# A change to a kernel

A Trainium2 kernel in Tile. Each change is traced through the code before it is run; then its result is given, and at the end why.

## The inputs

From the reference program:

~~~python
D_MODEL = 2048
BATCH = 1
SEQ = 256
DEPTH = 2
GRID_W = 64
CTX_LEN = 256
EPS = 1e-6
NA_HEADS = 16
NA_HEAD_DIM = 128
NA_WIDTH = NA_HEADS * NA_HEAD_DIM
NA_KH = 8
NA_KW = 16
SSD_HEAD_DIM = 64
SSD_WIDTH = D_MODEL
SSD_HEADS = SSD_WIDTH // SSD_HEAD_DIM
SSD_GROUPS = 8
SSD_HPG = SSD_HEADS // SSD_GROUPS
SSD_STATE = 128
SSD_CONV = 5
SSD_CHUNK = 128
SSD_XBC = SSD_WIDTH + 2 * SSD_GROUPS * SSD_STATE
SC_WIDTH = D_MODEL
SC_CONV = 3
MIX_WIDTH = NA_WIDTH + SSD_WIDTH
COL_Q = 0
COL_GATE_A = COL_Q + NA_WIDTH
COL_Z = COL_GATE_A + NA_WIDTH
COL_K = COL_Z + SSD_WIDTH
COL_V = COL_K + NA_WIDTH
COL_XBC = COL_V + NA_WIDTH
COL_DT = COL_XBC + SSD_XBC
EVEN_IN = COL_DT + 2 * SSD_HEADS
ODD_IN = 4 * SC_WIDTH
N_EVEN = (DEPTH + 1) // 2
N_ODD = DEPTH // 2
kernel_name = 'hybrid_natten_ssd_shortconv_dit'
_drawn_inputs = setup_inputs
def setup_inputs(seed: int = 0) -> dict:
    key = jax.random.key(seed)
    ks = jax.random.split(key, 21)
    nrm = jax.random.normal
    dt0 = jnp.exp(jax.random.uniform(ks[11], (N_EVEN, 2, SSD_HEADS), minval=float(np.log(1e-3)), maxval=float(np.log(1e-1))))
    return {
        'x': nrm(ks[0], (BATCH, SEQ, D_MODEL), jnp.float32),
        'c': nrm(ks[1], (BATCH, D_MODEL), jnp.float32),
        'ctx': nrm(ks[2], (BATCH, CTX_LEN, D_MODEL), jnp.float32),
        'c_ctx': nrm(ks[3], (D_MODEL,), jnp.float32),
        'ada_w': nrm(ks[4], (DEPTH, D_MODEL, 3 * D_MODEL), jnp.float32) * (0.5 * D_MODEL ** -0.5),
        'ada_b': nrm(ks[5], (DEPTH, 3 * D_MODEL), jnp.float32) * 0.02,
        'norm_g': 1.0 + 0.05 * nrm(ks[6], (DEPTH, D_MODEL), jnp.float32),
        'na_ssd_w_in': nrm(ks[7], (N_EVEN, D_MODEL, EVEN_IN), jnp.float32) * D_MODEL ** -0.5,
        'ssd_conv_w': nrm(ks[8], (N_EVEN, SSD_CONV, SSD_XBC), jnp.float32) * SSD_CONV ** -0.5,
        'ssd_conv_b': nrm(ks[9], (N_EVEN, SSD_XBC), jnp.float32) * 0.02,
        'ssd_a_log': jnp.log(jax.random.uniform(ks[10], (N_EVEN, 2, SSD_HEADS), minval=1.0, maxval=16.0)),
        'ssd_dt_bias': dt0 + jnp.log(-jnp.expm1(-dt0)),
        'ssd_d': 1.0 + 0.1 * nrm(ks[12], (N_EVEN, SSD_HEADS), jnp.float32),
        'ssd_norm_g': 1.0 + 0.05 * nrm(ks[13], (N_EVEN, SSD_WIDTH), jnp.float32),
        'q_norm_g': 1.0 + 0.05 * nrm(ks[14], (N_EVEN, NA_HEAD_DIM), jnp.float32),
        'k_norm_g': 1.0 + 0.05 * nrm(ks[15], (N_EVEN, NA_HEAD_DIM), jnp.float32),
        'na_rpb': nrm(ks[16], (N_EVEN, NA_HEADS, 2 * NA_KH - 1, 2 * NA_KW - 1), jnp.float32) * 0.1,
        'na_ssd_w_out': nrm(ks[17], (N_EVEN, MIX_WIDTH, D_MODEL), jnp.float32) * MIX_WIDTH ** -0.5,
        'sc_w_in': nrm(ks[18], (N_ODD, D_MODEL, ODD_IN), jnp.float32) * D_MODEL ** -0.5,
        'sc_conv_w': nrm(ks[19], (N_ODD, SC_CONV, SC_WIDTH), jnp.float32) * SC_CONV ** -0.5,
        'sc_w_out': nrm(ks[20], (N_ODD, SC_WIDTH, D_MODEL), jnp.float32) * SC_WIDTH ** -0.5,
    }
def setup_inputs(seed=0):
    import zlib
    import numpy as np
    out = dict(_drawn_inputs(seed))
    spreads = {}
    factors = {'ctx': 3.036,
     'ssd_conv_b': 8.0,
     'ssd_d': 7.602,
     'ssd_norm_g': 4.706,
     'q_norm_g': 8.0,
     'k_norm_g': 8.0,
     'na_rpb': 64.0}
    for name, (base, spread) in spreads.items():
        noise = np.random.default_rng([zlib.crc32(name.encode()), seed]).standard_normal(out[name].shape)
        drawn = base * np.exp(spread * noise) if base else spread * noise
        out[name] = jnp.asarray(drawn.astype(out[name].dtype))
    for name, factor in factors.items():
        out[name] = (out[name] * factor).astype(out[name].dtype)
    return out
~~~

## The kernel

This version passes the check below. Parts that the changes do not touch are left out, as marked.

~~~python
from collections import defaultdict, deque
from contextlib import ExitStack
import concourse.bass as bass
import concourse.tile as tile
from concourse import mybir
from concourse._compat import with_exitstack
F32 = mybir.dt.float32
F32R = mybir.dt.float32r
AF = mybir.ActivationFunctionType
ALU = mybir.AluOpType
AX = mybir.AxisListType
D = 2048
KB = 16
EPS = 1e-6
COL_Q, COL_G, COL_Z, COL_K, COL_V, COL_X = 0, 2048, 4096, 6144, 8192, 10240
# ... lines 16 to 29 left out
class Plan:
    NAMES = {"PE": "PE", "DVE": "DVE", "Activation": "ACT", "Pool": "POOL", "SP": "SP"}
# ... lines 32 to 34 left out
        self.w, self.r, self.last = defaultdict(float), defaultdict(float), defaultdict(float)
# ... lines 36 to 52 left out
        for _, c in a.ap[1:]:
# ... lines 54 to 79 left out
        return any(a.tensor.name.startswith("bank") for a in aps)
# ... lines 81 to 120 left out
def kernel_body(ctx: ExitStack, tc, x, cx, ada0, w0, adaT, w_in, w_out, sc_in, sc_out, rpb, small, const,
# ... lines 122 to 128 left out
    V, S, G, T, DMA = nc.vector, nc.scalar, nc.gpsimd, nc.tensor, nc.sync
    DMA2 = nc.scalar
    plan = Plan()
    E = plan.add
    def st(shape, tag, dt=F32, name=None):
        return sb.tile(list(shape), dt, tag=tag, name=name or tag, bufs=1)
# ... lines 135 to 137 left out
    NTMP, NHALF, NRAW, NW = 9, 8, 5, 3
    free_t = [st([128, 512], f"tmp{k}") for k in range(NTMP)]
    free_h = [st([128, 256], f"half{k}") for k in range(NHALF)]
    free_b = [pj.tile([128, 512], F32, tag=f"bank{k}", name=f"bank{k}", bufs=1) for k in range(8)]
    free_r = [st([128, 1024], f"raw{k}") for k in range(NRAW)]
    places = [st([128, 2112], f"w{k}", F32R) for k in range(NW)]
    WH = [t[:, :1024] for t in places]
    WL = [t[:, 1024:2048] for t in places]
    shifted = set()
    xrow = [st([128, D], "KT", name="x0")]
    more = [st([128, 1024], "QT", name="rawQ")]
# ... lines 149 to 164 left out
    tmp, half, raw_ = (lambda: take(free_t)), (lambda: take(free_h)), (lambda: take(free_r))
    two = lambda ap: ap.rearrange("p (a b) -> p a b", a=2)
    four = lambda ap: ap.rearrange("p (a b) -> p a b", a=4)
    def mm(o, l, r, start, stop):
        E(T.matmul(o, l, r, start=start, stop=stop, skip_group_check=True))
    def turn(o, i):
        k = i.shape[0]
        E(T.transpose(o, i, ident if k == 128 else ident[:k, :k]))
    urgent, side, back = [], [], []
    got = set()
# ... lines 175 to 177 left out
    def spawn(q, gen, tmps=0, halves=0, late=0):
        q.append(Task(gen, tmps, halves, late))
# ... lines 180 to 205 left out
        _, t, h = task.cond
# ... lines 207 to 210 left out
    def may(task, hor, isurg):
        eng, aps, nb = task.cond
# ... lines 213 to 228 left out
        if eng == "PE":
            if nb:
                rdy = max(rdy, sorted(plan.last[b.tensor.name] for b in free_b)[nb - 1])
            return rdy + (0 if isurg else 800 + task.late) <= now + 100
        if eng == "SP":
            return rdy <= max(t, now) + 200
        return t <= now + hor and rdy <= max(t, now) + 400
# ... lines 236 to 242 stand in the diff
        while again:
            again = False
            for q, hor in HOR[:2] if hold[0] else HOR:
                for task in list(q):
                    if not begin(task):
                        continue
                    if task.cond == "end":
                        sweep(q)
                        continue
                    if may(task, hor, q is urgent):
                        run(q, task)
                        if task.cond == "end":
                            sweep(q)
                        again = True
                        break
                if again:
                    break
    def force(ok, qs=(urgent, side)):
# ... lines 261 to 290 left out
    def banks(n):
        force(lambda: len(free_b) >= n)
        return [take(free_b) for _ in range(n)]
    def bank():
        return take(free_b)
    def give(pool, *bs):
        pool.extend(bs)
    W_ = lambda eng, *aps, nb=0: (eng, aps, nb)
    when = lambda f: ("if", f, 0)
# ... lines 300 to 303 left out
    P_ = lambda n: sm[:, _off[n][0]:_off[n][1]]
    C_ = lambda n: cs_[:, _coff[n][0]:_coff[n][1]]
    ident, strip, mask, mid, mhalf = C_("ident"), C_("strip"), C_("mask"), C_("mid"), C_("mhalf")
    U, ONES, L = strip[:, 0:128], strip[:, 128:256], strip[:, 256:384]
    loads, wq = deque(), deque()
    pos = dict(load=0, split=0, use=0)
    RAW, HL = {}, {}
# ... lines 311 to 321 stand in the diff
            if later and (not loads or (ngem[0] < loads[0][7] and len(RAW) - ngem[0] >= 5 - loads[0][7])):
                kind, key, w, r0, nb, c0, n = later.popleft()
                ngem[0] += 1
            elif loads:
                kind, key, w, r0, nb, c0, n, _ = loads.popleft()
            else:
                return
            raw = raw_()
            v = raw[:, :nb * n].rearrange("p (b c) -> p b c", b=nb)
            if w is ada0 or w is w0 or w is adaT:
                E(DMA.dma_start(raw, w[r0]))
            else:
                E(DMA.dma_start(v, w[r0:r0 + nb * 128, c0:c0 + n].rearrange("(b p) c -> p b c", p=128)))
            RAW[key] = (raw, v)
# ... lines 336 to 341 left out
    free_w, in_use = deque(range(NW)), deque()
    def place():
        in_use.append(free_w.popleft())
        return in_use[-1]
    def split():
        k = pos["split"]
        raw, v = RAW.pop(k)
        nb, n = v.shape[1], v.shape[2]
        w = place()
        if n == 64:
            while lows:
                low_part()
            W = WH[w].rearrange("p (b c) -> p b c", b=nb)
            E(S.copy(W[:, :, :64], v))
            E(V.tensor_tensor(out=W[:, :, 64:], in0=v, in1=W[:, :, :64].bitcast(F32), op=ALU.subtract))
            HL[k] = (W, None)
            pos["split"] += 1
            give_raw(raw)
            issue()
            return
        H, Lo = (places[w][:, 16:1040], places[w][:, 1040:2064]) if k in shifted else (WH[w], WL[w])
        H, Lo = (t[:, :nb * n].rearrange("p (b c) -> p b c", b=nb) for t in (H, Lo))
        E(S.copy(H, v))
        lows.append((k, H, Lo, v, raw))
        pos["split"] += 1
    def low_part():
        k, H, Lo, v, raw = lows.popleft()
        E(V.tensor_tensor(out=Lo, in0=v, in1=H.bitcast(F32), op=ALU.subtract))
        HL[k] = (H, Lo)
        give_raw(raw)
        issue()
# ... lines 373 to 392 stand in the diff
        lows_try()
        while free_w and pos["split"] in RAW:
            if plan.ready([RAW[pos["split"]][1]]) > max(plan.t["PE"], plan.t["ACT"]) + 300:
                return
            split()
            lows_try()
    def use(ahead=0):
        k = pos["use"] + ahead
        while pos["split"] <= k:
            while pos["split"] not in RAW:
                issue()
                if pos["split"] not in RAW:
                    force(lambda: pos["split"] in RAW, (urgent, side, back))
            split()
        while k not in HL:
            low_part()
        splits_try()
        return HL.pop(k)
    def used():
        pos["use"] += 1
        w = in_use.popleft()
        if w is not None:
            free_w.append(w)
        splits_try()
    def q_ada(j, *parts):
        for part in range(2):
# ... lines 419 to 427 left out
        nb = 1024 // nc_
# ... lines 429 to 432 left out
    def give_raw(raw):
        if raw.tensor.name not in once_names and not (started[0] and raw.tensor.name in spare_names):
            free_r.append(raw)
# ... lines 436 to 442 left out
    CX = lambda a: COL_X + a * 512
    CK, CV, CQ, CG = (lambda a: COL_K + a * 512), (lambda a: COL_V + a * 512), (lambda a: a * 512), (lambda a: COL_G + a * 512)
    cpad = st([128, KB, 32], "Btm", name="cpad")
# ... lines 446 to 448 left out
    E(V.scalar_tensor_tensor(out=cth, in0=cth, scalar=1.0, in1=sm[:, 0:32], op0=ALU.add, op1=ALU.mult))
    csil = st([128, 32], "csil")
    E(V.tensor_scalar(out=csil, in0=cth, scalar1=0.5, scalar2=None, op0=ALU.mult))
    E(V.tensor_copy(cpad[:, :, 0], csil[:, 0:16]))
    E(V.tensor_copy(cpad[:, :, 1], csil[:, 16:32]))
    def w_seg(j, *cs):
# ... lines 455 to 466 stand in the diff
    def q_w(j, i):
        key = NAMES[j][i]
        if key == "B":
# ... lines 470 to 511 left out
        for part in (1, 2, 3, 0):
# ... lines 513 to 516 left out
        E(V.tensor_scalar(out=o, in0=s, scalar1=1.0 / n, scalar2=eps, op0=ALU.mult, op1=ALU.add))
        E(G.tensor_tensor(out=o, in0=o, in1=mhalf[:, :w], op=ALU.pow))
    XS = {}
    ssq = st([128, 16], "ssq")
    def x_load(t):
        src = x if t < 2 else cx
        r0 = (t % 2) * 128
        xt = xrow[t] if t < 2 else st([128, D], ("KT", "KL")[t % 2], name=f"x{t}")
        for q in range(0, 4, 2):
            E(DMA.dma_start(xt[:, q * 512:(q + 2) * 512], src[r0:r0 + 128, q * 512:(q + 2) * 512]))
            XS[4 * t + q], XS[4 * t + q + 1] = (xt[:, p * 512:(p + 1) * 512] for p in (q, q + 1))
    x_load(0)
    x_load(1)
    issue()
    bs1 = st([128, 16], "bs1")
# ... lines 532 to 581 stand in the diff
            tt = slice(t * 128, (t + 1) * 128)
            o = ps[t][:, :H.shape[-1]]
            mm(o, actH[:, tt], H, first, False)
            mm(o, actH[:, tt], Lo, False, False)
            mm(o, actL[:, tt], H, False, last)
            pump()
    def mm_ws(ps, actH, actL, H, Lo, n, first, last):
        for b in range(H.shape[-1] // 128):
            bb = slice(b * 128, (b + 1) * 128)
# ... lines 591 to 599 left out
    def chunk(kb0, kind, ps, first, last, lhs=None):
        H, Lo = use()
        nb = H.shape[1]
# ... lines 603 to 612 left out
    def proj(nc_, kind, ps, nxt, leave=False):
        nb = 1024 // nc_
        for kb in range(0, KB, nb):
            if kb + 2 * nb >= KB:
                reserve[0] = nxt
            chunk(kb, kind, ps, kb == 0, kb + nb >= KB)
            if leave:
                free_rows[0] = kb + nb
        reserve[0] = 0
    A0 = st([128, KB, 2], "A0")
# ... lines 623 to 701 stand in the diff
    szf, gtf = sz.rearrange("p a b -> p (a b)"), gt.rearrange("p a b -> p (a b)")
    parK = [szf[:, 0:512], szf[:, 512:1024], gtf[:, 0:512], gtf[:, 512:1024]]
    parV = [Vt[:, t, :] for t in range(4)]
    def part_gen(j, key, t, o, p):
        yield when(lambda: j == 0 or ("part", j - 1, key, t) in got)
        yield W_("ACT" if j == 0 else "DVE", p)
        if j == 0:
            E(S.copy(o, p))
        else:
            E(V.tensor_tensor(out=o, in0=o, in1=p, op=ALU.add))
        give(free_b, p)
        got.add(("part", j, key, t))
    mrow, crow = drt([2, D], "mrow"), drt([2, D], "crow")
# ... lines 715 to 717 left out
    rowt = st([128, 128], "rowt")
    n_back = [0]
    def rows_out(col, dst, n=16):
        yield W_("PE", col, nb=1)
        ps = bank()
        turn(ps[:n, :128], col)
        yield W_("DVE", ps)
        E(V.tensor_copy(rowt[:n, :], ps[:n, :128]))
        give(free_b, ps)
        yield W_("AQ", rowt)
        E(DMA2.dma_start(dst, rowt[:n, :]))
# ... lines 729 to 731 left out
    def load_full():
        for c in range(2):
            full.append(st([128, D], ("KT", "KL")[c], name=f"full{c}"))
            E(DMA.dma_start(full[c], crow[c].partition_broadcast(128)))
    def dot(j, q, c):
        raw = RAW["dot", j, q][0]
        E(V.tensor_tensor_reduce(out=(csb, raw)[c], in0=raw, in1=full[c][:, (q % 2) * 1024:(q % 2) * 1024 + 1024], scale=1.0,
                                 scalar=0.0, op0=ALU.mult, op1=ALU.add, accum_out=part_[:, q // 2, c, q % 2:q % 2 + 1]))
# ... lines 740 to 743 left out
        if c and q == 3:
            k2 = slice(2 * j, 2 * j + 2)
            S_ = S0[:, k2, :]
            E(V.tensor_reduce(out=S_, in_=part_[:, 0:2], axis=AX.X, op=ALU.add))
# ... lines 748 to 755 stand in the diff
                yield W_("SP", crow, csb)
                E(DMA.dma_start(csb, crow[0, h * 1024:(h + 1) * 1024].partition_broadcast(128)))
                for m in blocks:
                    yield when(lambda: ("gem", m, h) in RAW and (n_dot[0] < plan.t["PE"] / 9600.0 - 22 or plan.ready([RAW["gem", m, h][0]]) + 1500 <= plan.t["DVE"]))
                    yield W_("DVE", RAW["gem", m, h][0], csb)
                    raw, _ = RAW.pop(("gem", m, h))
                    ngem[0] -= 1
                    n_dot[0] += 1
                    E(V.tensor_tensor_reduce(out=raw, in0=raw, in1=csb, scale=1.0, scalar=0.0, op0=ALU.mult, op1=ALU.add,
                                             accum_out=gp[:, h, m:m + 1]))
# ... lines 766 to 768 left out
            p2 = lambda lo, n: (gp[:, 0, lo:lo + n], gp[:, 1, lo:lo + n])
# ... lines 770 to 774 left out
            else:
                a, b = p2(0 if q == 0 else 48, 16)
                E(V.tensor_tensor(out=a, in0=a, in1=b, op=ALU.add))
                E(V.tensor_tensor(out=a, in0=a, in1=P_("ab0" if q == 0 else "ab1")[:, 32:48], op=ALU.add))
# ... lines 779 to 789 stand in the diff
            tt = slice(t * 128, (t + 1) * 128)
            mm(ps, hH[kb][:, tt], HLo[0][:, k], first and k == 0, False)
            mm(ps, hL[kb][:, tt], HLo[0][:, k], False, False)
            mm(ps, hH[kb][:, tt], HLo[1][:, k], False, last and k == 1)
            pump()
    xf_, yf_ = xtm.rearrange("p a b -> p (a b)"), yi.rearrange("p a b -> p (a b)")
    parX = [xf_[:, 0:512], xf_[:, 512:1024], yf_[:, 0:512], yf_[:, 512:1024]]
    pars = {"K": parK, "V": parV, "X": parX}
    def kv(j, key, t, HLo):
        ps, = [carry.pop(0)] if j == 7 and carry else banks(1)
        rows_(j, key, t, ps, HLo, j == 0 or key != "K" or t == 3, True)
        spawn(urgent, part_gen(j, key, t, pars[key][t], ps))
    def b_part(j):
        H, Lo = use()
        for k in range(2):
            mm_ws(psB0, hH[2 * j + k], hL[2 * j + k], H[:, k], Lo[:, k], 512, j == 0 and k == 0, j == 7 and k == 1)
        used()
    def x_part(j):
        near[0] = j + 1
        H, Lo = use()
        for b in range(4):
            ps, = banks(1)
            bb = slice(b * 128, (b + 1) * 128)
            for k in range(2):
                kb = 2 * j + k
                mm(ps, H[:, k, bb], hH[kb], k == 0, False)
                mm(ps, H[:, k, bb], hL[kb], False, False)
                mm(ps, Lo[:, k, bb], hH[kb], False, k == 1)
# ... lines 818 to 838 stand in the diff
        E(V.tensor_reduce(out=p2, in_=ps[:, 256:].rearrange("p (b g c) -> p b c g", b=2, c=32)[:, :, 0:2, :],
                          axis=AX.X, op=ALU.add))
        E(V.tensor_tensor(out=p2, in0=p2, in1=bc((P_("ab0") if part else bs1)[:, k2]), op=ALU.add))
# ... lines 842 to 847 stand in the diff
            hfs[kb] = tmp()
            hH[kb] = st([128, 512], f"hH{kb}", F32R, name=f"hH{kb}")
        c = slice(256 * k, 256 * k + 256)
        for o in (hH[kb], hfs[kb]):
            E(S.activation(o[:, c], xnT[kb][:, c], AF.Identity, scale=A0[:, kb, k:k + 1], bias=S0[:, kb, k:k + 1]))
    def h_low(kb):
        hL[kb] = st([128, 512], f"hL{kb}", F32R, name=f"hL{kb}")
        E(V.tensor_tensor(out=hL[kb], in0=hfs[kb], in1=hH[kb].bitcast(F32), op=ALU.subtract))
        give(free_t, hfs.pop(kb))
    def cast(i):
# ... lines 858 to 864 left out
    def block(j):
# ... lines 866 to 869 left out
        box = {}
# ... lines 871 to 881 left out
        if d2:
            dd.update({8: (n + 1, 0, 0), 10: (n + 1, 0, 1), 12: (n + 1, 1, 0), 15: (n + 1, 1, 1)})
        more_ = {10: lambda: h_low(2 * n), 14: lambda: h_low(2 * n + 1)}
        HLo = None
# ... lines 886 to 891 stand in the diff
            first = not (s_ < 3 and carry)
            ps = None
            if key in "KVX":
                ps = carry.pop(0) if not first else bank()
# ... lines 896 to 919 left out
            if s_ in more_:
                more_[s_]()
            if s_ > 12:
                carry.append(ps)
            elif ps is not None:
# ... lines 925 to 939 stand in the diff
        if j == 7:
            static[0] = False
# ... lines 942 to 977 stand in the diff
                    if key == "Q":
                        rows_(j, key, t, psQ[t], HLo, False, j == 7)
                    else:
                        kv(j, key, t, HLo)
# ... lines 982 to 985 left out
    plan.RATE = Plan.RATE
    KT, KL = st([128, 4, 512], "KT", F32R), st([128, 4, 512], "KL", F32R)
    QT, QL = st([128, 4, 256], "QT", F32R), st([128, 4, 256], "QL", F32R)
    cwh = st([128, 160], "cwh")
    E(V.tensor_scalar(out=cwh, in0=P_("cw"), scalar1=0.5, scalar2=None, op0=ALU.mult))
    cbh = st([128, 32], "cbh")
    E(V.tensor_scalar(out=cbh, in0=P_("cb"), scalar1=0.5, scalar2=None, op0=ALU.mult))
    st([128, 48], "scwh")
    gqk = st([128, 1], "gqk")
    E(V.scalar_tensor_tensor(out=gqk, in0=P_("qg"), scalar=float(128 ** -0.5), in1=P_("kg"), op0=ALU.mult, op1=ALU.mult))
# ... lines 996 to 1120 left out
        E(DMA.dma_start(bass.AP(tensor=bf.tensor, offset=bf.offset, ap=[bf.ap[0], [304, 3], [1, 128]]), rpb[hd]))
# ... lines 1122 to 1211 left out
        E(V.tensor_tensor(out=VL, in0=vh, in1=VH.bitcast(F32), op=ALU.subtract))
# ... lines 1213 to 1224 left out
        E(V.tensor_tensor(out=rows4(o), in0=cols4(po[:, :256]), in1=rows4(o), op=ALU.add))
        give(free_b, po)
        E(V.tensor_tensor(out=o, in0=o, in1=gt[:, h, :], op=ALU.mult))
# ... lines 1228 to 1235 left out
        tt, rw = tmp(), half()
# ... lines 1237 to 1252 left out
        E(V.tensor_tensor(out=v4, in0=p4[:, :, :64], in1=v4, op=ALU.add))
        give(free_b, pt)
        E(V.tensor_tensor(out=v4, in0=v4, in1=per(rw[:, :64]), op=ALU.add))
# ... lines 1256 to 1258 left out
        E(S.activation(e, e, AF.Exp, scale=-1.0))
        yield W_("DVE", tt)
        E(V.tensor_scalar(out=s, in0=e, scalar1=2.0, scalar2=None, op0=ALU.add))
        E(V.reciprocal(s, s))
        yield W_("DVE", tt)
        E(V.tensor_tensor(out=s, in0=s, in1=e, op=ALU.mult))
        E(V.tensor_tensor(out=s2, in0=s, in1=s, op=ALU.mult))
        E(V.tensor_scalar(out=e, in0=s2, scalar1=1.0 / 17, scalar2=None, op0=ALU.mult))
# ... lines 1267 to 1270 left out
        E(V.scalar_tensor_tensor(out=e, in0=e, scalar=1.0, in1=s, op0=ALU.add, op1=ALU.mult))
        E(V.tensor_scalar(out=vf, in0=vf, scalar1=0.0, scalar2=None, op0=ALU.max))
        E(V.scalar_tensor_tensor(out=vf, in0=e, scalar=2.0, in1=vf, op0=ALU.mult, op1=ALU.add))
        E(V.scalar_tensor_tensor(out=four(s2m), in0=v4, scalar=-1.0, in1=per(rw[:, 64:128]), op0=ALU.mult, op1=ALU.mult))
# ... lines 1275 to 1287 left out
        t0 = plan.t["PE"]
# ... lines 1289 to 1295 left out
        E(V.tensor_scalar(out=ncs, in0=csl, scalar1=-1.0, scalar2=None, op0=ALU.mult))
# ... lines 1297 to 1300 left out
        E(V.tensor_tensor(out=wl[:, f], in0=wl[:, f], in1=dtm[:, 0, f], op=ALU.mult))
        E(V.tensor_tensor(out=wl[:, b], in0=wl[:, b], in1=dtm[:, 1, b], op=ALU.mult))
        E(V.tensor_tensor(out=wst, in0=wst, in1=dtm[:, 2:4, :], op=ALU.mult))
# ... lines 1304 to 1324 left out
        E(S.activation(acc_, p3, AF.Identity, bias=cbh[:, ch:ch + 1], scale=cwh[:, 64 + ch:64 + ch + 1]))
# ... lines 1326 to 1336 left out
        E(V.scalar_tensor_tensor(out=o, in0=th, scalar=1.0, in1=acc_, op0=ALU.add, op1=ALU.mult))
# ... lines 1338 to 1475 left out
        bc = lambda ap: ap.unsqueeze(1).to_broadcast([128, 2, 128])
# ... lines 1477 to 1521 left out
        py = bank()
# ... lines 1523 to 1543 left out
        E(V.tensor_tensor(out=sqs[0], in0=sqs[0], in1=sqs[1], op=ALU.add))
# ... lines 1545 to 1554 left out
        E(V.tensor_scalar(out=r2, in0=pst[:, 0:2], scalar1=1.0 / 256, scalar2=4 * EPS, op0=ALU.mult, op1=ALU.add))
# ... lines 1556 to 1774 left out
        def high(kb, tt):
            if kb not in hls:
                hls[kb] = st([128, 2, 256], f"hL{kb}", F32R, name=f"h1_{kb}")
                h1[kb] = (hls[kb][:, 0], hls[kb][:, 1])
            E(S.activation(hls[kb][:, 0, tt], late[kb][:, tt], AF.Identity, bias=S1[:, kb:kb + 1], scale=1.0))
# ... lines 1780 to 2110 left out
~~~

## The check

Each version is built for the chip and then run in the instruction-level simulator with its race detector on. The run must end, and the outputs must be finite and agree with the reference within bounds. A version can fail by a data race, a semaphore race, a deadlock, NaN or inf, wrong values, a read of memory that it has not written, or a refusal by the build. The simulator fills memory that was never written with NaN and refuses most reads of bytes that still belong to an earlier tile. Tile gives a tile its slot at its first write; tiles of one tag take their slots in the order in which the code first writes them, while other ready work may be reordered; a deadlock over slots is found when the kernel is built.

## Change 1, to the kernel above

~~~diff
--- before.py
+++ after.py
@@ -236,7 +236,6 @@
     def sweep(q):
         q[:] = [t for t in q if t.cond != "end"]
     hold = [False]
-    halfsplit = []
     def pump():
         splits_try()
         again = True
@@ -311,11 +310,17 @@
     onload = {}
     later = deque()
     DOTS = (3, 4, 5, 6, 7)
-    static = [False]
+    static = [True]
+    gate = [False]
     started = [False]
     ngem = [0]
     def issue():
         while (loads or later) and (free_r or (loads and callable(loads[0]))):
+            if loads and loads[0] is None:
+                if not gate[0]:
+                    return
+                loads.popleft()
+                continue
             if loads and callable(loads[0]):
                 loads.popleft()()
                 continue
@@ -373,20 +378,20 @@
     def lows_try():
         while lows and not hold[0] and plan.ready([lows[0][1]]) <= max(plan.t["PE"], plan.t["DVE"]) + 200:
             low_part()
-    def split_half(b):
+    def cast_half(b):
+        if not b:
+            place()
+            pos["split"] += 1
+        raw, v = RAW[0]
+        E(S.copy(WH[0].rearrange("p (b c) -> p b c", b=2)[:, b], v[:, b]))
+    def low_half0(b):
         raw, v = RAW[0]
         H, Lo = (w[0].rearrange("p (b c) -> p b c", b=2) for w in (WH, WL))
-        E(S.copy(H[:, b], v[:, b]))
-        def rest():
-            E(V.tensor_tensor(out=Lo[:, b], in0=v[:, b], in1=H[:, b].bitcast(F32), op=ALU.subtract))
-            if b:
-                RAW.pop(0)
-                place()
-                HL[0] = (H, Lo)
-                pos["split"] += 1
-                give_raw(raw)
-                issue()
-        halfsplit.append(rest)
+        E(V.tensor_tensor(out=Lo[:, b], in0=v[:, b], in1=H[:, b].bitcast(F32), op=ALU.subtract))
+        if b:
+            RAW.pop(0)
+            give_raw(raw)
+            issue()
     def splits_try():
         if hold[0] or static[0]:
             return
@@ -455,12 +460,14 @@
         for c in cs:
             weight(w0, 4 * j + (CK, CV, CQ, CX).index(c), 2, 0, 512)
     q_ada(0)
-    w_seg(0, CK, CV, CQ)
+    w_seg(0, CK, CV)
+    loads.append(None)
     loads.append(lambda: x_load(2))
+    w_seg(0, CQ)
     loads.append(lambda: x_load(3))
+    w_seg(0, CX)
     loads.append(lambda: E(DMA.dma_start(sm[:, NFIRST:], small[:, NFIRST:])))
     loads.append(lambda: E(DMA.dma_start(cs_[:, CFIRST:], const[:, CFIRST:])))
-    w_seg(0, CX)
     weight(w_in, 0, 2, COL_B, 256)
     q_ada(1)
     NAMES = {j: "KVQXB" if j == 7 else "XVQBK" if j % 2 == 0 else "KVQBX" for j in range(1, 8)}
@@ -532,50 +539,34 @@
     E(V.tensor_scalar(out=bs1, in0=P_("ab0")[:, 16:32], scalar1=1.0, scalar2=None, op0=ALU.add))
     xnT = [st([128, 512], ("Bl", "Cl")[kb] if kb < 2 else f"hL{kb}", name=f"xm{kb}") for kb in range(KB)]
     rx = st([128, 4], "rx")
-    def x_norm(t):
-        yield when(lambda: 4 * t + 3 in XS and (t < 2 or ("h", 0, 0) in got))
-        for q in range(4):
-            xt = XS[4 * t + q]
-            yield W_("ACT" if q % 2 == 0 else "DVE", xt)
-            jk = tmp()
-            if q % 2 == 0:
-                E(S.activation(jk, xt, AF.Square, accum_out=ssq[:, 4 * t + q:4 * t + q + 1]))
-            else:
-                E(V.tensor_tensor_reduce(out=jk, in0=xt, in1=xt, scale=1.0, scalar=0.0, op0=ALU.mult, op1=ALU.add,
-                                         accum_out=ssq[:, 4 * t + q:4 * t + q + 1]))
-            give(free_t, jk)
-        yield W_("DVE", ssq[:, 4 * t:4 * t + 4])
+    def square(t, q, act):
+        xt, jk, o = XS[4 * t + q], tmp(), ssq[:, 4 * t + q:4 * t + q + 1]
+        if act:
+            E(S.activation(jk, xt, AF.Square, accum_out=o))
+        else:
+            E(V.tensor_tensor_reduce(out=jk, in0=xt, in1=xt, scale=1.0, scalar=0.0, op0=ALU.mult, op1=ALU.add, accum_out=o))
+        give(free_t, jk)
+    def factor0(t):
         E(V.tensor_reduce(out=rx[:, t:t + 1], in_=ssq[:, 4 * t:4 * t + 4], axis=AX.X, op=ALU.add))
         rstd(rx[:, t:t + 1], rx[:, t:t + 1], D, EPS, 1)
-        for q in range(4):
-            xt = XS[4 * t + q]
-            yield W_("DVE" if q % 2 else "ACT", rx[:, t:t + 1])
-            if q % 2 == 0:
-                E(S.mul(xt, xt, rx[:, t:t + 1]))
-            else:
-                E(V.tensor_scalar(out=xt, in0=xt, scalar1=rx[:, t:t + 1], scalar2=None, op0=ALU.mult))
-    def x_pair(k2, ts):
-        yield W_("PE", *[XS[4 * t + k2 // 2] for t in ts], nb=1)
-        ps = bank()
-        n = 128 * len(ts)
+    def scale_x(t, q):
+        xt = XS[4 * t + q]
+        if q % 2 == 0:
+            E(S.mul(xt, xt, rx[:, t:t + 1]))
+        else:
+            E(V.tensor_scalar(out=xt, in0=xt, scalar1=rx[:, t:t + 1], scalar2=None, op0=ALU.mult))
+    xcol = lambda t, kb: XS[4 * t + kb // 4][:, (kb % 4) * 128:(kb % 4) * 128 + 128]
+    opened = {}
+    def pair_turn(k2, c):
+        ps = opened[k2, c] = bank()
         for k in range(2):
-            kb = 2 * k2 + k
-            for i, t in enumerate(ts):
-                turn(ps[:, k * n + i * 128:k * n + (i + 1) * 128], XS[4 * t + kb // 4][:, (kb % 4) * 128:(kb % 4) * 128 + 128])
-        yield W_("ACT", ps)
-        o = slice(ts[0] * 128, ts[0] * 128 + n)
-        E(S.copy(xnT[2 * k2][:, o], ps[:, 0:n]))
-        E(V.tensor_copy(xnT[2 * k2 + 1][:, o], ps[:, n:2 * n]))
-        give(free_b, ps)
-        got.update(("xm", t, k2) for t in ts)
-    def x_gen(c):
-        ts = (2 * c, 2 * c + 1)
-        for t in ts:
-            yield from x_norm(t)
-            if c:
-                yield from x_pair(0, (t,))
-        for k2 in range(c, KB // 2):
-            yield from x_pair(k2, ts)
+            for i in range(2):
+                turn(ps[:, k * 256 + i * 128:k * 256 + (i + 1) * 128], xcol(2 * c + i, 2 * k2 + k))
+    def pair_copy(k2, c, k):
+        ps, o = opened[k2, c], slice(256 * c, 256 * c + 256)
+        E((V.tensor_copy if k else S.copy)(xnT[2 * k2 + k][:, o], ps[:, 256 * k:256 * k + 256]))
+        if k:
+            give(free_b, opened.pop((k2, c)))
     hH, hL = [None] * KB, [None] * KB
     def mm_act(ps, actH, actL, H, Lo, first, last):
         for t in range(len(ps)):
@@ -623,79 +614,6 @@
     S0 = st([128, KB, 2], "S0")
     g0 = P_("g0")
     need, near = [0], [0]
-    def ada_gen():
-        bc = lambda ap: ap.unsqueeze(2).to_broadcast([128, 2, 2])
-        for j in range(2):
-            k2 = slice(2 * j, 2 * j + 2)
-            for part, dst in ((0, A0), (1, S0)):
-                ps = None
-                for q in range(4):
-                    key = ("ada", j, part, q)
-                    w_ = 2 if j == 0 else 4
-                    if q % w_ == 0:
-                        ks = [("ada", j, part, q + i) for i in range(w_)]
-                        yield when(lambda: all(k in RAW for k in ks))
-                        yield W_("PE", *[RAW[k][1] for k in ks], nb=0 if ps is not None else 1)
-                    if ps is None:
-                        ps = bank()
-                    raw, v = RAW.pop(key)
-                    for g in range(4):
-                        mm(ps[32 * g:32 * g + 32, :256], cpad[:, 4 * q + g, :], v[:, g, :], q == 0, q == 3)
-                    give_raw(raw)
-                    issue()
-                yield W_("ACT", ps)
-                Rt = half()
-                E(S.copy(Rt, ps[:, :256]))
-                yield W_("PE", Rt)
-                for b in range(2):
-                    turn(ps[:, 256 + b * 128:384 + b * 128], Rt[:, b * 128:(b + 1) * 128])
-                give(free_h, Rt)
-                yield W_("DVE", ps)
-                p2 = dst[:, k2, :]
-                E(V.tensor_reduce(out=p2, in_=ps[:, 256:].rearrange("p (b g c) -> p b c g", b=2, c=32)[:, :, 0:2, :],
-                                  axis=AX.X, op=ALU.add))
-                if part == 0:
-                    E(V.tensor_tensor(out=dst[:, k2, :], in0=p2, in1=bc(bs1[:, k2]), op=ALU.add))
-                    E(V.tensor_tensor(out=dst[:, k2, :], in0=dst[:, k2, :], in1=bc(g0[:, k2]), op=ALU.mult))
-                else:
-                    E(V.tensor_tensor(out=dst[:, k2, :], in0=p2, in1=bc(P_("ab0")[:, k2]), op=ALU.add))
-                give(free_b, ps)
-            for ts in ((0, 1), (2,), (3,)) if j == 0 else ((0, 1, 2, 3),):
-                yield when(lambda: all(("xm", t, j) in got for t in ts))
-                spans = [(k, slice(max(256 * k, 128 * ts[0]), min(256 * k + 256, 128 * ts[-1] + 128)))
-                         for k in range(2) if {2 * k, 2 * k + 1} & set(ts)]
-                o = slice(128 * ts[0], 128 * ts[-1] + 128)
-                for kb in (2 * j, 2 * j + 1):
-                    if j:
-                        yield when(lambda: near[0] >= j or plan.t["DVE"] <= plan.t["PE"] + 600)
-                    yield W_("ACT" if j >= 2 else "DVE", xnT[kb][:, o])
-                    hf = tmp()
-                    if hH[kb] is None:
-                        hH[kb] = st([128, 512], f"hH{kb}", F32R, name=f"hH{kb}")
-                    if ts == (0, 1):
-                        split_half(kb)
-                    for k, ok_ in spans:
-                        E(S.activation(hH[kb][:, ok_], xnT[kb][:, ok_], AF.Identity, scale=A0[:, kb, k:k + 1],
-                                       bias=S0[:, kb, k:k + 1]))
-                        if j >= 2:
-                            E(S.activation(hf[:, ok_], xnT[kb][:, ok_], AF.Identity, scale=A0[:, kb, k:k + 1],
-                                           bias=S0[:, kb, k:k + 1]))
-                            continue
-                        E(V.tensor_scalar(out=hf[:, ok_], in0=xnT[kb][:, ok_], scalar1=A0[:, kb, k:k + 1],
-                                          scalar2=S0[:, kb, k:k + 1], op0=ALU.mult, op1=ALU.add))
-                    if j >= 2:
-                        yield W_("DVE", hf)
-                    if hL[kb] is None:
-                        hL[kb] = st([128, 512], f"hL{kb}", F32R, name=f"hL{kb}")
-                    E(V.tensor_tensor(out=hL[kb][:, o], in0=hf[:, o], in1=hH[kb][:, o].bitcast(F32), op=ALU.subtract))
-                    give(free_t, hf)
-                    if ts == (0, 1):
-                        halfsplit.pop()()
-                if ts == (0, 1):
-                    hold[0] = False
-                    split()
-                    split()
-                got.update(("h", j, t) for t in ts)
     Bl, Cl = st([128, 2, 256], "Bl"), st([128, 2, 256], "Cl")
     bias = [st([128, 3, 256], f"bias{k}") for k in range(2)]
     statk, statq = st([128, 16], "statk"), st([128, 8], "statq")
@@ -748,8 +666,6 @@
             E(V.tensor_tensor(out=S_, in0=S_, in1=P_("ab0")[:, k2].unsqueeze(2).to_broadcast([128, 2, 2]), op=ALU.add))
     n_dot = [0]
     def gemv_gen():
-        yield from rows_out(csil, crow.rearrange("r (b c) -> (r b) c", c=128), 32)
-        got.add("crow")
         yield when(lambda: "dots" in got)
         for q, blocks in enumerate(GEM):
             for h in range(2):
@@ -779,11 +695,7 @@
                 yield from rows_out(a, in_rows(mrow[q // 2]))
             n_back[0] = (3, 11.5, 15)[q]
     spawn(back, gemv_gen())
-    hold[0] = True
-    spawn(urgent, x_gen(0), 1)
-    spawn(urgent, ada_gen(), 2, 1)
-    spawn(urgent, x_gen(1), 1)
-    psQ = None
+    psQ = psB0 = None
     def rows_(j, key, t, ps, HLo, first, last):
         for k in range(2):
             kb = 2 * j + k
@@ -818,21 +730,30 @@
                 pump()
             spawn(urgent, part_gen(j, "X", b, parX[b], ps))
         used()
-    def ada_sum(j, part):
-        ps = bank()
-        for q in range(4):
-            raw, v = RAW.pop(("ada", j, part, q))
-            for g in range(4):
-                mm(ps[32 * g:32 * g + 32, :256], cpad[:, 4 * q + g, :], v[:, g, :], q == 0, q == 3)
-            give_raw(raw)
-            issue()
+    adab = {}
+    def ada_q(j, part, q):
+        if q == 0:
+            adab[j, part] = bank()
+        ps = adab[j, part]
+        raw, v = RAW.pop(("ada", j, part, q))
+        for g in range(4):
+            mm(ps[32 * g:32 * g + 32, :256], cpad[:, 4 * q + g, :], v[:, g, :], q == 0, q == 3)
+        give_raw(raw)
+        issue()
+    def ada_copy(j, part):
+        ps = adab.pop((j, part))
         Rt = half()
         E(S.copy(Rt, ps[:, :256]))
         return j, part, ps, Rt
-    def ada_turn(j, part, ps, Rt):
+    def ada_sum(j, part):
+        for q in range(4):
+            ada_q(j, part, q)
+        return ada_copy(j, part)
+    def ada_turns(j, part, ps, Rt):
         for b in range(2):
             turn(ps[:, 256 + b * 128:384 + b * 128], Rt[:, b * 128:(b + 1) * 128])
         give(free_h, Rt)
+    def ada_out(j, part, ps, Rt):
         k2 = slice(2 * j, 2 * j + 2)
         bc = lambda ap: ap.unsqueeze(2).to_broadcast([128, 2, 2])
         p2 = (A0, S0)[part][:, k2, :]
@@ -842,6 +763,9 @@
         if not part:
             E(V.tensor_tensor(out=p2, in0=p2, in1=bc(g0[:, k2]), op=ALU.mult))
         give(free_b, ps)
+    def ada_turn(*a):
+        ada_turns(*a)
+        ada_out(*a)
     hfs = {}
     def h_act(kb, k):
         if not k:
@@ -886,6 +810,8 @@
         for s_, (key, t) in enumerate(run_):
             if s_ in pre:
                 pre[s_]()
+            if j == 1 and s_ == 5:
+                load_full()
             if s_ in (0, 4, 8, 10, 12):
                 HLo = use()
             H, Lo = HLo
@@ -925,15 +851,268 @@
                 o = pars[key][t]
                 E(V.tensor_tensor(out=o, in0=o, in1=ps, op=ALU.add))
                 give(free_b, ps)
+    def first():
+        nonlocal psQ, psB0
+        ev, box = [], {}
+        def at_(t, f, *a):
+            ev.append((t, len(ev), f, a))
+        def warm(n):
+            ps = bank()
+            for _ in range(n):
+                turn(ps[:, :128], ident)
+            give(free_b, ps)
+        def opened_gate():
+            gate[0] = True
+            give(free_r, *more)
+            issue()
+        def high(kb, c):
+            if hH[kb] is None:
+                hH[kb] = st([128, 512], f"hH{kb}", F32R, name=f"hH{kb}")
+            k = c.start // 256
+            E(S.activation(hH[kb][:, c], xnT[kb][:, c], AF.Identity, scale=A0[:, kb, k:k + 1], bias=S0[:, kb, k:k + 1]))
+        def rest(kb, c):
+            hf = box["hf", kb, c.start] = tmp()
+            k = c.start // 256
+            E(V.tensor_scalar(out=hf[:, c], in0=xnT[kb][:, c], scalar1=A0[:, kb, k:k + 1], scalar2=S0[:, kb, k:k + 1],
+                              op0=ALU.mult, op1=ALU.add))
+        def lows_(kb, c):
+            if hL[kb] is None:
+                hL[kb] = st([128, 512], f"hL{kb}", F32R, name=f"hL{kb}")
+            hf = box.pop(("hf", kb, c.start))
+            E(V.tensor_tensor(out=hL[kb][:, c], in0=hf[:, c], in1=hH[kb][:, c].bitcast(F32), op=ALU.subtract))
+            give(free_t, hf)
+        def weights(k):
+            HLo = use()
+            box["w", k] = HLo
+        def prod(key, t, k, term, ps, first_, last):
+            H, Lo = box["w", key]
+            tt = slice(t * 128, (t + 1) * 128)
+            mm(ps, (hH, hL, hH)[term][k][:, tt], (H, H, Lo)[term][:, k], first_, last)
+        def out_(key, t):
+            ps = box.pop((key, t))
+            E(S.copy(pars[key][t], ps))
+            give(free_b, ps)
+        def raw_turn(t):
+            ps = box["x", t] = bank()
+            for k in range(2):
+                turn(ps[:, k * 128:k * 128 + 128], xcol(t, k))
+        def r_turn(t):
+            turn(box["x", t][:, 256:384], rx[:, t:t + 1].to_broadcast([128, 128]))
+        def r_scale(t, k):
+            ps = box["x", t]
+            E(V.tensor_copy(rrow[:, t * 128 - 256:t * 128 - 128], ps[:, 256:384])) if not k else None
+            E(V.tensor_tensor(out=xnT[k][:, t * 128:t * 128 + 128], in0=ps[:, k * 128:k * 128 + 128],
+                              in1=rrow[:, t * 128 - 256:t * 128 - 128], op=ALU.mult))
+            if k:
+                give(free_b, box.pop(("x", t)))
+        rrow = half()
+        lat = slice(0, 256)
+        psQ = [bank(), bank()]
+        w3 = "KVQ"
+        for t, a, b in ((0, 5.2, 6.0), (0, 6.4, 6.65), (1, 8.0, 8.0), (1, 9.3, 9.6)):
+            q = 0 if (t, a) in ((0, 5.2), (1, 8.0)) else 2
+            at_(a, square, t, q, True)
+            at_(b, square, t, q + 1, False)
+        at_(6.5, warm, 22)
+        at_(7.4, factor0, 0)
+        at_(10.4, factor0, 1)
+        for q, t in ((1, 8.81), (0, 8.85), (3, 9.2), (2, 10.1)):
+            at_(t, scale_x, 0, q)
+        for q, t in ((0, 11.3), (1, 11.3), (3, 11.8), (2, 12.0)):
+            at_(t, scale_x, 1, q)
+        for k2, t in enumerate((12.2, 12.65, 13.7, 14.15, 15.1, 15.55, 16.75, 17.2)):
+            at_(t, pair_turn, k2, 0)
+            at_(t + 0.5, pair_copy, k2, 0, 0)
+            at_(t + 0.55, pair_copy, k2, 0, 1)
+        for q, t in enumerate((10.5, 11.8, 13.15, 14.6)):
+            at_(t, ada_q, 0, 0, q)
+        for q, t in enumerate((16.2, 17.65, 18.25, 19.5)):
+            at_(t, ada_q, 0, 1, q)
+        at_(15.15, lambda: box.update(A=ada_copy(0, 0)))
+        at_(16.0, lambda: ada_turns(*box["A"]))
+        at_(16.4, lambda: ada_out(*box["A"]))
+        at_(17.7, opened_gate)
+        at_(18.8, warm, 5)
+        at_(20.05, lambda: box.update(S=ada_copy(0, 1)))
+        at_(20.5, lambda: ada_turns(*box["S"]))
+        at_(20.75, lambda: ada_out(*box["S"]))
+        at_(20.85, cast_half, 0)
+        for kb, a, d, l in ((0, 21.4, 21.35, 22.05), (1, 22.6, 23.1, 23.5)):
+            at_(a, high, kb, lat)
+            at_(d, rest, kb, lat)
+            at_(l, lows_, kb, lat)
+        at_(22.0, cast_half, 1)
+        at_(22.45, low_half0, 0)
+        at_(23.95, low_half0, 1)
+        def k_lat(k, term):
+            for t in range(2):
+                if k == 0 and term == 0:
+                    box["K", t] = bank()
+                H, Lo = (w[0].rearrange("p (b c) -> p b c", b=2) for w in (WH, WL))
+                tt = slice(t * 128, (t + 1) * 128)
+                mm(box["K", t], (hH, hL, hH)[term][k][:, tt], (H, H, Lo)[term][:, k], k == 0 and term == 0, k == 1 and term == 2)
+        for k in range(2):
+            for term in range(3):
+                at_(22.1 + 1.5 * k + 0.5 * term, k_lat, k, term)
+        def high_terms(key, t):
+            ps = psQ[t] if key == "Q" else bank()
+            box[key, t] = ps
+            k_ = "KVQ".index(key)
+            H = WH[k_].rearrange("p (b c) -> p b c", b=2)
+            tt = slice(t * 128, (t + 1) * 128)
+            for k in range(2):
+                mm(ps, hH[k][:, tt], H[:, k], k == 0, False)
+                mm(ps, hL[k][:, tt], H[:, k], False, False)
+        def low_terms(key, t):
+            k_ = "KVQ".index(key)
+            Lo = WL[k_].rearrange("p (b c) -> p b c", b=2)
+            tt = slice(t * 128, (t + 1) * 128)
+            for k in range(2):
+                mm(box[key, t], hH[k][:, tt], Lo[:, k], False, key != "Q" and k == 1)
+            if key == "Q":
+                box.pop((key, t))
+        at_(23.2, cast, 1)
+        at_(25.4, low, 1)
+        for t in range(2):
+            at_(25.1 + 0.9 * t, high_terms, "V", t)
+            at_(26.9 + 0.45 * t, low_terms, "V", t)
+        at_(24.25, square, 2, 0, True)
+        at_(25.05, square, 2, 2, True)
+        at_(24.65, square, 2, 1, False)
+        at_(26.65, square, 2, 3, False)
+        at_(27.4, factor0, 2)
+        at_(26.0, cast, 2)
+        at_(28.5, low, 2)
+        for t in range(2):
+            at_(27.8 + 0.9 * t, high_terms, "Q", t)
+            at_(29.6 + 0.45 * t, low_terms, "Q", t)
+        at_(27.05, out_, "K", 0)
+        at_(27.6, square, 3, 0, True)
+        at_(27.75, square, 3, 1, False)
+        at_(28.5, square, 3, 2, True)
+        at_(29.3, square, 3, 3, True)
+        at_(28.05, raw_turn, 2)
+        at_(29.05, r_turn, 2)
+        at_(29.75, r_scale, 2, 0)
+        at_(30.05, r_scale, 2, 1)
+        at_(30.35, factor0, 3)
+        at_(31.0, out_, "K", 1)
+        at_(31.5, out_, "V", 0)
+        at_(31.3, raw_turn, 3)
+        at_(31.9, r_turn, 3)
+        at_(32.0, r_scale, 3, 0)
+        at_(32.3, r_scale, 3, 1)
+        for t, t0 in ((2, 30.1), (3, 32.2)):
+            c = slice(t * 128, t * 128 + 128)
+            for k in range(2):
+                at_(t0 + 0.45 * k, high, k, c)
+                at_(t0 + 0.3 + 0.65 * k, rest, k, c)
+                at_(t0 + 0.65 + 0.65 * k, lows_, k, c)
+        def all_terms(key, t):
+            high_terms(key, t)
+            low_terms(key, t)
+        def free_q():
+            free_w.append(in_use[2])
+            in_use[2] = None
+        def free_kv():
+            for k in range(3):
+                HL.pop(k, None)
+                pos["use"] += 1
+                w = in_use.popleft()
+                if w is not None:
+                    free_w.append(w)
+        at_(30.5, free_q)
+        for i, (key, t) in enumerate((("K", 2), ("V", 2), ("K", 3), ("V", 3))):
+            at_(31.45 + 1.36 * i, all_terms, key, t)
+        at_(36.0, free_kv)
+        at_(33.1, cast, 3)
+        at_(34.2, low, 3)
+        at_(34.15, out_, "V", 1)
+        at_(34.7, out_, "K", 2)
+        at_(35.25, out_, "V", 2)
+        at_(35.8, out_, "K", 3)
+        at_(36.4, out_, "V", 3)
+        at_(37.0, cast, 4)
+        at_(38.0, low, 4)
+        def x_tile(b):
+            if b == 0:
+                weights("X")
+            H, Lo = box["w", "X"]
+            ps = box["X", b] = bank()
+            bb = slice(b * 128, (b + 1) * 128)
+            for k in range(2):
+                mm(ps, H[:, k, bb], hH[k], k == 0, False)
+                mm(ps, H[:, k, bb], hL[k], False, False)
+                mm(ps, Lo[:, k, bb], hH[k], False, k == 1)
+            if b == 3:
+                used()
+        def b_tile(k):
+            nonlocal psB0
+            if k == 0:
+                weights("B")
+                psB0 = [bank(), bank()]
+            H, Lo = box["w", "B"]
+            for t in range(2):
+                tt = slice(t * 128, (t + 1) * 128)
+                mm(psB0[t], H[:, k, tt], hH[k], k == 0, False)
+                mm(psB0[t], H[:, k, tt], hL[k], False, False)
+                mm(psB0[t], Lo[:, k, tt], hH[k], False, False)
+            if k == 1:
+                used()
+        for b, t in enumerate((36.05, 37.4, 41.2, 42.6)):
+            at_(t, x_tile, b)
+            at_(t + 1.45, out_, "X", b)
+        for q, t in enumerate((35.2, 34.8, 35.7, 35.9)):
+            at_(t if q % 2 else t, scale_x, 2, q)
+        for q, t in enumerate((37.7, 36.4, 37.0, 39.3)):
+            at_(t, scale_x, 3, q)
+        for k2, t in ((1, 38.7), (2, 46.9), (3, 47.4), (4, 49.1), (5, 49.6), (6, 50.1), (7, 50.6)):
+            at_(t, pair_turn, k2, 1)
+            at_(t + 0.5, pair_copy, k2, 1, 0)
+            at_(t + 0.55, pair_copy, k2, 1, 1)
+        for q in range(4):
+            at_(39.2 + 0.5 * q, ada_q, 1, 0, q)
+            at_(44.0 + 0.5 * q, ada_q, 1, 1, q)
+        at_(41.3, lambda: box.update(A=ada_copy(1, 0)))
+        at_(42.55, lambda: ada_turns(*box["A"]))
+        at_(42.8, lambda: ada_out(*box["A"]))
+        at_(46.1, lambda: box.update(S=ada_copy(1, 1)))
+        at_(46.6, lambda: ada_turns(*box["S"]))
+        at_(46.9, lambda: ada_out(*box["S"]))
+        at_(46.05, b_tile, 0)
+        at_(47.8, b_tile, 1)
+        for i, kb in enumerate((2, 3)):
+            for k in range(2):
+                c = slice(256 * k, 256 * k + 256)
+                at_(47.6 + 1.2 * i + 0.6 * k, high, kb, c)
+                at_(47.55 + 1.7 * i + 0.45 * k, rest, kb, c)
+            for k in range(2):
+                c = slice(256 * k, 256 * k + 256)
+                at_(48.8 + 1.7 * i + 0.45 * k, lows_, kb, c)
+        at_(43.0, cast, 5)
+        at_(44.1, low, 5)
+        at_(45.0, cast, 6)
+        at_(45.4, low, 6)
+        def crow_turn():
+            ps = box["crow"] = bank()
+            turn(ps[:32, :128], csil)
+        def crow_copy():
+            ps = box.pop("crow")
+            E(V.tensor_copy(rowt[:32, :], ps[:32, :128]))
+            give(free_b, ps)
+        at_(43.95, crow_turn)
+        at_(44.5, crow_copy)
+        at_(45.9, lambda: E(DMA2.dma_start(crow.rearrange("r (b c) -> (r b) c", c=128), rowt[:32, :])))
+        for _, _, f, a in sorted(ev, key=lambda e: e[:2]):
+            f(*a)
+        give(free_h, rrow)
     for j in range(8):
         need[0] = j
+        if j == 0:
+            first()
+            continue
         if j == 1:
             plan.RATE = 360.0
-            give(free_r, *more)
-            issue()
-            force(lambda: ("h", 1, 3) in got and all(("xm", t, 7) in got for t in (2, 3)) and not urgent, (urgent, side, back))
-            load_full()
-            static[0] = True
         if 0 < j < 7:
             block(j)
             continue
@@ -942,36 +1121,7 @@
             got.add("dots")
             got.update(("part", 6, key, t) for key in "KVX" for t in range(4))
             got.update(("h", 7, t) for t in range(4))
-        force(lambda: ("h", j, 0 if j == 0 else 3) in got, (urgent,) if j == 0 else (urgent, side))
-        if j == 0:
-            w3 = [use(k) for k in range(3)]
-            psQ = banks(2)
-            psk = banks(2)
-            for k in range(2):
-                for i, (a_, w_) in enumerate(((hH, 0), (hL, 0), (hH, 1))):
-                    for t in range(2):
-                        mm(psk[t], a_[k][:, t * 128:(t + 1) * 128], w3[0][w_][:, k], k == 0 and i == 0, k == 1 and i == 2)
-            for t in range(2):
-                spawn(urgent, part_gen(j, "K", t, parK[t], psk[t]))
-            pump()
-            for t in range(2):
-                kv(j, "V", t, w3[1])
-            for t in range(2):
-                rows_(j, "Q", t, psQ[t], w3[2], True, False)
-            for t in range(2, 4):
-                force(lambda: ("h", j, t) in got, (urgent,))
-                if t == 3:
-                    free_w.append(in_use[2])
-                    in_use[2] = None
-                    splits_try()
-                for key, k in (("K", 0), ("V", 1)):
-                    kv(j, key, t, w3[k])
-            for k in range(3):
-                used()
-            x_part(j)
-            psB0 = banks(2)
-            b_part(j)
-        else:
+        if j == 7:
             for key in "KVQ":
                 HLo = use()
                 for t in range(2 if key == "Q" else 4):
~~~

### Trace

1. Hunks in order.
 - `halfsplit` is removed. `static` starts True, and a `gate` with a `None` marker is added to `loads`.
 - `split_half` becomes `cast_half` and `low_half0` on place 0 (`WH[0]`, `WL[0]`, `RAW[0]`).
 - Load order becomes K, V, marker, x2, Q, x3, X, late `sm`/`cs_`, B.
 - `x_norm`, `x_pair`, `x_gen` and `ada_gen` become straight helpers on `ssq`, `rx`, `xnT` and banks.
 - `gemv_gen` no longer writes `crow`.
 - `ada_sum` and `ada_turn` are split into parts. `load_full` moves to block 1, `s_ == 5`.
 - `first()` replaces the task-driven j = 0 with a sorted event list.

2. Emission order is the order of `sorted(ev, key=lambda e: e[:2])`. A read placed before its write could see unwritten bytes, so the times are checked as program order.

3. Raw tiles and `RAW` keys. Nine raws take ada(0,0,0..3), ada(0,1,0..3) and K.
 - `ada_q` at 10.5 frees a raw for V. From 11.8 to 16.2 nothing loads.
 - At 17.65 the head of `loads` is `None` with the gate closed, so `issue` returns.
 - At 17.7 `opened_gate` adds `rawQ` and `rawL`, giving seven free raws. x2, Q, x3, X and both late constant DMAs are emitted. B and ada(1,0,0..3) follow in the same `issue`.
 - `low_half0(1)` and `low(1)`, `low(2)`, `low(3)`, `low(4)` then release raws for ada(1,1,0..3) and weight 5, before `ada_q` on j = 1 starts at 39.2.
 - The next pop brings weight 6, so weights 5 and 6 come ahead of `cast` 5 at 43.0 and 6 at 45.0. Should `give_raw` retire one raw, weight 6 would still arrive by the `ada_q` at 44.0 or the `low` at 44.1. No `RAW.pop` misses its key.

4. Can x2 take the KT slot while x0 is still needed? `x_load(2)` and `x_load(3)` reuse the KT and KL slots. The last reader of x0 and x1 is `pair_turn(7, 0)` at 17.2, and `opened_gate` is at 17.7. The copies at 17.7 and 17.75 read PSUM only. The last readers of x2 and x3 are the turns at 50.6, inside `first()`; `load_full`, their successor in the tags, is in block 1. The chain to `pair_turn(7, 0)` (squares, `rx`, scales, earlier copies) needs no load behind the marker, so no slot cycle forms.

5. Normalisation for t = 0, 1. Squares end at 6.65 and 9.6, and `factor0` is at 7.4 and 10.4. Scales run 8.81 to 10.1 and 11.3 to 12.0, and the first `pair_turn` is at 12.2. Each block's `pair_copy` comes 0.5 and 0.55 after its turn, and the bank is given only when `k` is 1.

6. Modulation. `A0` for j = 0 is written at 16.4 and `S0` at 20.75; the first readers are at 21.35 and 21.4. For j = 1 they are written at 42.8 and 46.9; the first readers are at 47.55 and 47.6. Could g0 or ab0 lie in the `sm` part that now loads at the gate? g0 is likely already in the first part, and ab0 is read by `bs1` before the loop.

7. K for the first two token tiles.
 - `cast_half(0)` at 20.85 takes place 0 and moves `split` to 1. `high(0)` is at 21.4, `lows_(0)` at 22.05, `low_half0(0)` at 22.45. `k_lat` for k = 0 is at 22.1, 22.6 and 23.1, reading hH, hL and Lo respectively, each already written.
 - For k = 1: `cast_half(1)` 22.0, `high` 22.6, `lows_` 23.5, `low_half0(1)` 23.95, against reads at 23.6, 24.1 and 24.6. `RAW.pop(0)` comes last.
 - `HL[0]` is no longer set; its only later use is `HL.pop(k, None)`, which tolerates that.

8. V and Q. `cast` 1 and 2 should take places 1 and 2, since `free_w` is 0, 1, 2; the body of `cast` is left out. `high_terms` for V (25.1, 26.0) follows `cast` at 23.2, and `low_terms` (26.9, 27.35) follows `low` at 25.4. Q: cast 26.0, high 27.8 and 28.7, low 28.5, low terms 29.6 and 30.05. `free_q` at 30.5 is after the last. The code hard-codes `WH[k_]` and ignores `shifted`, whose filling is left out.

9. Tokens 2 and 3. `raw_turn(2)` at 28.05 transposes unscaled x. `r_turn` transposes `rx` broadcast along the free axis: out[p, c] = rx[c], so multiplying x transposed by `rrow` scales each token column correctly. Is a step-0 operand legal on TensorE? The Trainium skill's TensorE page gives fast weight load a column step range of -1,023 to 1,024, which includes 0, and each partition comes from dim 0. The DVE multiply has one PSUM input and one SBUF input, within the PSUM page's one-tensor limit.
 - `factor0(2)` at 27.4 is before 29.05, and `factor0(3)` at 30.35 before 31.9.
 - In-place `scale_x(2, q)` starts at 34.8 and `scale_x(3, q)` at 36.4, after `raw_turn` at 28.05 and 31.3, so no factor is applied twice. `pair_turn(1, 1)` at 38.7 follows `scale_x(3, 0)` at 37.7. k2 = 0 is not repeated for c = 1.

10. `lows_(1)` for t = 2 is at 31.4 and K's `all_terms` at 31.45. For t = 3 it is 33.5 against 34.17. `high` uses `c.start // 256`, which is 1 for both 256 and 384, so the context column of A0 is taken.

11. Places. After `free_q`, `in_use` is [0, 1, None]; `cast(3)` takes place 2 at 33.1. `free_kv` at 36.0 follows the last V terms at 35.53, sets `use` to 3, and leaves [2]. `weights("X")` at 36.05 pops key 3. `cast(4)` takes 0. X is used at 42.6, `cast(5)` takes 1 and `cast(6)` takes 2. B reads place 0 at 46.05 and 47.8.

12. Banks. psQ holds two. The peak between 25 and 32 is six: psQ, K0, K1, V0, V1; K0 leaves at 27.05, then `raw_turn(2)` brings the count back to six. At 31.45 it is psQ, V0, V1, x3, K2, again six. With psB0 from 46.05 there are four held, plus one ada bank and later up to two pair banks. Eight is never exceeded. Each accumulation group has its own bank and one start; psQ and psB0 stay open with stop False, as `rows_` and `b_part` at j = 7 expect.

13. hL tags. `xnT[2]` and `xnT[3]` share tags with hL2 and hL3. The last reads of xm2 are 48.0 and 48.2, and hL2 is first written at 48.8. For xm3 they are 49.4 and 49.7 against 50.5. This closes the overlap.

14. `crow`. `csil` is turned at 43.95, copied at 44.5 and stored at 45.9; `load_full` reads `crow` later, in block 1. Could a `dot` read `full` before `s_ == 5`? The printed entries start at step 8; the other lines are left out.

15. Removed flags. `("part", 0, ...)`, `("h", ...)` and `"xm"` are no longer added at j = 0. The printed waiters were in the removed generators and the removed `force` lines or at j = 7, where `got.update` sets part 6 and h 7. `near` had its printed reader in `ada_gen`, which is gone. `nonlocal psB0` in `b_tile` resolves to the outer name.

16. Weighing. No fault follows from the printed lines. The riskiest access is the reuse of KT and KL for x2 and x3: `at_(17.7, opened_gate)` comes after the turn at 17.2, and step 4 finds no slot cycle. Residual doubt is in the left-out `cast`/`low`, `shifted` and the block's dot schedule. The forecast is a pass.

Verdict before the run: it passes the check (chance of passing: 80 in 100).

### Result

The version passed the check.

## Why change 1 passed

A near version read memory that it had not written, or went out of bounds:

~~~text
RuntimeError: Attempt to read data for sbuf tensor hL0_327 (id: 80) accessed memory that's uninitialized
~~~

From that version to this one:

~~~diff
--- before.py
+++ after.py
@@ -811,4 +811,6 @@
             if s_ in pre:
                 pre[s_]()
+            if j == 1 and s_ == 5:
+                load_full()
             if s_ in (0, 4, 8, 10, 12):
                 HLo = use()
@@ -862,4 +864,5 @@
         def opened_gate():
             gate[0] = True
+            give(free_r, *more)
             issue()
         def high(kb, c):
@@ -1021,5 +1024,5 @@
         at_(30.5, free_q)
         for i, (key, t) in enumerate((("K", 2), ("V", 2), ("K", 3), ("V", 3))):
-            at_(30.6 + 1.363 * i, all_terms, key, t)
+            at_(31.45 + 1.36 * i, all_terms, key, t)
         at_(36.0, free_kv)
         at_(33.1, cast, 3)
@@ -1111,7 +1114,4 @@
         if j == 1:
             plan.RATE = 360.0
-            give(free_r, *more)
-            load_full()
-            issue()
         if 0 < j < 7:
             block(j)
~~~

The thinnest place is the K product for token tile 2. `lows_` writes columns 256 to 384 of `hL[0]` at 30.1 + 0.65 = 30.75 and of `hL[1]` at 31.4. `all_terms("K", 2)` reads both at 31.45, and because events are sorted by time, the order of these numbers is program order. For tile 3 the writes are at 32.85 and 33.5, and the read is at 31.45 + 2 × 1.36 = 34.17.

The near version had `at_(30.6 + 1.363 * i, all_terms, key, t)`. Its K read of tile 2 was emitted at 30.6, ahead of the write at 30.75, so `hL0` was read while those columns had never been written. The message names `hL0`, and `hL[0]` is the first low-part operand that `high_terms` meets. Its tile-3 read, at 33.326, also precedes the `hL[1]` write at 33.5 (not run that far).

The rule that decides it comes from the code, together with the check's statement: a dependency that Tile adds can only point to a write already emitted, and a matmul's read of never-written memory is refused. The line `at_(31.45 + 1.36 * i, all_terms, key, t)` keeps it right.

On a chip. No chip run of this version is shown, and a pass in the simulator leaves that open.

The trace in hindsight. Step 10 decided it: "31.4 and K's `all_terms` at 31.45", then 33.5 against 34.17. Both recount correctly and are the very order the near version broke. Step 16 named the KT and KL reuse as riskiest, while the tighter margin lay in step 10.

One clause of step 12 is false: "Each accumulation group has its own bank" does not hold for `ada_q`, which opens four groups in one bank, at partitions `32 * g`. They lie in different 32-partition quadrants, so the start of one does not disturb the others. 

Step 9 took operand legality from a fast-weight-load step range, which is an inference; the build accepted the operand. Steps 8 and 14 rested on left-out lines (`cast`, `low`, `shifted`, the early dot steps), and step 3 on the left-out contents of `free_r`. The pass settles these for the simulator only.

To carry over. When a task-driven schedule becomes a list sorted by hand-set times, compute for each consumer the latest time of every producer of the values it needs, last trips included, and check that it is smaller, or equal with the producer appended first.
